# Conformer-style convolution block and MLP, then attention with gated FFN

A Trainium2 kernel in Tile, and a series of changes to it. Each change is traced through the code, then its result is given.

The kernel works on 256 tokens of 2048 channels: a normalised causal depthwise convolution module and a squared-ReLU MLP come first, then two attention branches and a gated FFN. Most weights stream by DMA into `wf` tiles in the order of `weights()`; `take` hands them out with a load ahead, and values are parted into high and low F32R tiles whose products TensorE accumulates in PSUM tiles. In the convolution each block of 128 channels goes to one of three queues, "dve", "pool" or "pe", and `taps` advances their generators between the input projections. Finished blocks are summed into `mean`; after `PILOT` blocks an estimate `pilot` is kept, `centre` subtracts it from each summed block and squares the result, and `into_var` adds the squares to `var`, the other half of the PSUM tile `both`. Tile derives the semaphores from the reads and writes of each tile and gives out the slots of a tag in the order of first writes.

## The inputs

The reference program's inputs, by name, type and shape:

~~~text
x: float32 [1, 256, 2048]
c: float32 [1, 2048]
norm1_g: float32 [1, 2048]
norm2_g: float32 [1, 2048]
mod_w: float32 [1, 2048, 12288]
mod_b: float32 [1, 12288]
mlp_w1: float32 [1, 2048, 8192]
mlp_w2: float32 [1, 8192, 2048]
conv_w_in: float32 [1, 2048, 4096]
conv_b_in: float32 [1, 4096]
conv_dw_w: float32 [1, 31, 2048]
conv_dw_b: float32 [1, 2048]
conv_ln_g: float32 [1, 2048]
conv_ln_b: float32 [1, 2048]
conv_w_out: float32 [1, 2048, 2048]
conv_b_out: float32 [1, 2048]
moba_w_qkv: float32 [0, 2048, 6144]
moba_q_g: float32 [0, 128]
moba_k_g: float32 [0, 128]
moba_w_o: float32 [0, 2048, 2048]
fox_w_in: float32 [0, 2048, 8208]
fox_b_f: float32 [0, 16]
fox_q_g: float32 [0, 128]
fox_k_g: float32 [0, 128]
fox_w_o: float32 [0, 2048, 2048]
c_2: float32 [1, 2048]
w_ada_2: float32 [1, 2048, 12288]
b_ada_2: float32 [1, 12288]
norm1_w_2: float32 [1, 2048]
w_in_2: float32 [1, 2048, 8704]
q_norm_w_2: float32 [1, 128]
k_norm_w_2: float32 [1, 128]
nat_rpb_2: float32 [1, 8, 15, 31]
w_oa_2: float32 [1, 1024, 2048]
w_ob_2: float32 [1, 1024, 2048]
w_out_2: float32 [1, 2048, 2048]
norm2_w_2: float32 [1, 2048]
w_ffn_gate_2: float32 [1, 2048, 5632]
w_ffn_up_2: float32 [1, 2048, 5632]
w_ffn_down_2: float32 [1, 5632, 2048]
final_w_2: float32 [2048]
~~~

## The kernel

This version passes the check below. Parts that the changes do not touch are left out, as marked.

~~~python
import math
from contextlib import ExitStack, contextmanager
import numpy as np
import concourse.bass as bass
import concourse.tile as tile
from concourse import mybir
F32 = mybir.dt.float32
F32R = mybir.dt.float32r
AF = mybir.ActivationFunctionType
ALU = mybir.AluOpType
AX = mybir.AxisListType
P = 128
D = 2048
KB = D // P
S = 256
HD = 128
GRID_W = 64
NA_ROWS = 8
NA_COLS = 16
CONV_W = 31
D_FF = 8192
D_FF2 = 5632
EPS = 1e-6
SCALE = HD ** -0.5
FF_GROUPS = (16, 14, 14)
AHEAD = 1
CONV_PACE = 1.1
FILL = 6
PILOT = 8
WOUT_PACE = 1.2
MLP_PACE = 0.64
MERGE_PACE = 1.5
FFN_PACE = 0.18
QKV_PACE = 0.3
EARLY = 6
SLICES = 8
NATIVE = (8, 11, 14)
PE_CONV = (4, 14, 15)
POOL_CONV = (1, 3, 5, 7, 9, 12)
NPROD = 8
NU = 7
PAD = 4
TAPS = 10
POOL_TAPS = 9
LAG = 2
RING = 6
QKV_ORDER = [8, 9, 10, 11, *range(8)] + [b + i for i in range(8) for b in (12, 20, 28)]
_VEC = [
# ... lines 49 to 51 left out
    ("final_w_2", 16), ("q_norm_w_2", 1), ("k_norm_w_2", 1), ("conv_dw_w", 16 * CONV_W),
    ("conv_pe_w", 32 * len(PE_CONV)),
]
VOFF = {}
# ... lines 56 to 59 left out
NVEC = _o
C_ID, C_COS, C_SIN, C_ROT, C_FLIP, C_MASK, C_REP, NCONST = 0, 128, 384, 640, 768, 896, 960, 992
class Builder:
    def __init__(self, ctx, tc, a):
        self.tc, self.nc, self.a = tc, tc.nc, a
        pool = lambda n, b, **k: ctx.enter_context(tc.tile_pool(name=n, bufs=b, **k))
# ... lines 66 to 74 left out
        self.between = None
        self.plan, self.ahead = self.weights(), []
    @contextmanager
    def in_order(self):
        block = self.nc.cur_bb.bb.instructions
        n = len(block)
        yield
        last = {}
        for i in block[n:]:
            if i.engine in last:
                self.tc.add_manual_dep(
                    i, last[i.engine],
                    mybir.DependencyInfo(mybir.DependencyClass.NoSync, mybir.DependencyReason.DATA),
                    reason="in_order")
            last[i.engine] = i.name
    def nm(self, s):
        self.n += 1
        return f"{s}_{self.n}"
    def t1(self, w=S):
        return self.tp.tile([P, w], F32, tag="t1", name=self.nm("t1"))
    def t2(self):
        return self.tp.tile([P, 2, S], F32, tag="t2", bufs=2, name=self.nm("t2"))
    def small(self, w=16):
        return self.tp.tile([P, w], F32, tag="sm", bufs=4, name=self.nm("sm"))
    def keep(self, shape, name):
        return self.big.tile(shape, F32, tag=name, name=name)
    def mmps(self):
        return self.ps.tile([P, 2 * S], F32, tag="mm", name=self.nm("mm"))
    def aux(self):
        return self.ps.tile([P, 2 * S], F32, tag="aux", bufs=3, name=self.nm("aux"))
    def vec(self, name, i=0, n=1):
        o = VOFF[name] + i
        return self.vecs[:, o:o + n]
    def split(self, hi, lo, src):
        self.nc.scalar.copy(hi, src)
        self.nc.vector.tensor_tensor(out=lo, in0=src, in1=hi, op=ALU.subtract)
    def weights(self):
        a = self.a
        out = []
        for j in range(EARLY, 16):
            out += [(a["conv_in"][16 + j], 16, j not in NATIVE), (a["conv_in"][j], 16)]
        out += [(a["conv_out"][j], 16, j >= 3) for j in range(16)]
        for g in range(4):
            out += [(a["w1"][g * 16 + j], 16) for j in range(16)]
            out += [(a["w2"][j][:, g * D:(g + 1) * D], 16) for j in range(16)]
        out += [(a["win"][b], 16) for b in QKV_ORDER]
        out += [(a["win"][b], 16) for b in (36, 52)]
        for j in range(16):
            if j < 15:
                out += [(a["win"][b + j + 1], 16) for b in (36, 52)]
            out.append((a["oab"][j], 16))
        out += [(a["wout"][j], 16) for j in range(16)]
        f0 = 0
        for n in FF_GROUPS:
            out += [((a["wg"] if j % 2 == 0 else a["wu"])[f0 + j // 2], 16) for j in range(2 * n)]
            out += [(a["wd"][j][:, f0 * P:(f0 + n) * P], n) for j in range(16)]
            f0 += n
        return out
    def take(self, ahead=AHEAD):
        self.ask(ahead + 1)
        return self.ahead.pop(0)
    def ask(self, n):
        while self.plan and len(self.ahead) < n:
            self.ahead.append(self.load_w(*self.plan.pop(0)))
    def load_w(self, src, nk=16, parted=True):
        w = self.wp.tile([P, nk, P], F32, tag="wf", name=self.nm("wf"))
        self.nc.sync.dma_start(out=w, in_=src.rearrange("p (k c) -> p k c", c=P))
        if not parted:
            return w
        parts = []
        for k0 in range(0, nk, 8):
            n = min(8, nk - k0)
            wh = self.sp.tile([P, n, P], F32R, tag="wh", name=self.nm("wh"))
            wl = self.sp.tile([P, n, P], F32R, tag="wl", name=self.nm("wl"))
            self.nc.scalar.copy(wh, w[:, k0:k0 + n, :])
            if self.between:
                self.between()
            self.nc.vector.tensor_tensor(out=wl, in0=w[:, k0:k0 + n, :], in1=wh, op=ALU.subtract)
            parts.append((wh, wl))
        return parts
    def mm(self, ps, w, k, x, first, last):
        wh, wl = w[k // 8]
        h, l = wh[:, k % 8, :], wl[:, k % 8, :]
        full = x.rearrange("p a t -> p (a t)")
        def main():
            self.nc.tensor.matmul(ps, lhsT=h, rhs=full, start=first, stop=last, skip_group_check=True)
        def corr():
            self.nc.tensor.matmul(ps[:, :S], lhsT=l, rhs=x[:, 0, :], start=False, stop=False, skip_group_check=True)
        if last:
            corr()
            main()
        else:
            main()
            corr()
    def mm_one(self, w, x, nk):
        ps = self.mmps()
        for k in range(nk):
            wh, wl = w[k // 8]
            h, l = wh[:, k % 8, :], wl[:, k % 8, :]
            for i, (a, b) in enumerate(((h, 0), (h, 1), (l, 0))):
                self.nc.tensor.matmul(ps[:, :S], lhsT=a, rhs=x[:, k, b], start=(k == 0 and i == 0),
                                      stop=(k == nk - 1 and i == 2))
        return ps
    def mm_group(self, ws, x, ks, xs=None):
        xs = xs or ks
        pss = [self.mmps() for _ in ws]
        for i, (k, kx) in enumerate(zip(ks, xs)):
            for ps, w in zip(pss, ws):
                self.mm(ps, w, k, x[:, kx], i == 0, i == len(ks) - 1)
        return pss
    def linear(self, n, x, nk, evict, step=None, lead=3):
        j = 0
        while j < n:
            g = lead if j == 0 else 1
            g = min(g, n - j)
            ws = [self.take() for i in range(g)]
            pss = self.mm_group(ws, x, list(range(nk)))
            for i in range(g):
                evict(j + i, pss[i])
                if step:
                    step()
            j += g
    def total(self, ps, bias=None, out=None):
        nc = self.nc
        tb = self.t1()
        s = self.t1() if out is None else out
        if bias is None:
            nc.scalar.copy(tb, ps[:, S:])
        else:
            nc.scalar.activation(tb, ps[:, S:], AF.Identity, bias=bias)
        nc.vector.tensor_tensor(out=s, in0=ps[:, :S], in1=tb, op=ALU.add)
        return s
    def mod_part(self, src, part, cvec, bias, out):
        nc = self.nc
        H = D // 2
        red = self.small()
        for half in range(2):
            acc = self.wp.tile([P, H], F32, tag="acc", bufs=1, name=self.nm("acc"))
            c0 = part * D + half * H
            for k in range(0, KB, 2):
                w = self.wp.tile([P, 2, H], F32, tag="wf", name=self.nm("wm"))
                nc.sync.dma_start(out=w, in_=src[k * P:(k + 2) * P, c0:c0 + H].rearrange("(k p) c -> p k c", p=P))
                for i in range(2):
                    if k + i == 0:
                        nc.vector.tensor_scalar_mul(acc, w[:, 0], cvec[:, 0:1])
                    else:
                        nc.vector.scalar_tensor_tensor(out=acc, in0=w[:, i], scalar=cvec[:, k + i:k + i + 1], in1=acc,
                                                       op0=ALU.mult, op1=ALU.add)
                yield
            for g in range(2):
                tr = self.aux()
                for j in range(4):
                    nc.tensor.transpose(tr[:, j * P:(j + 1) * P], acc[:, (4 * g + j) * P:(4 * g + j + 1) * P],
                                        self.ident)
                nc.vector.tensor_reduce(out=red[:, 8 * half + 4 * g:8 * half + 4 * g + 4],
# ... lines 230 to 232 left out
    def mod_part_pe(self, src, part, cpad, bias, out):
        nc = self.nc
        row = self.aux()
        for k in range(KB):
            w = self.wp.tile([P, D], F32, tag="wf", name=self.nm("wm"))
            nc.sync.dma_start(out=w, in_=src[k * P:(k + 1) * P, part * D:(part + 1) * D])
            for j in range(4):
                nc.tensor.matmul(row[32 * j:32 * j + 32, :], lhsT=cpad[:, k], rhs=w[:, j * 512:(j + 1) * 512],
                                 start=(k == 0), stop=(k == KB - 1), skip_group_check=True)
            yield
        rows = self.t2().rearrange("p a t -> p (a t)")
        nc.scalar.copy(rows, row)
        tr = self.aux()
        for b in range(4):
            nc.tensor.transpose(tr[:, b * P:(b + 1) * P], rows[:, b * P:(b + 1) * P], self.ident)
        nc.vector.tensor_tensor(out=out.rearrange("p (j b) -> p j b", j=4),
                                in0=tr.rearrange("p (b j c) -> p j b c", b=4, j=4)[:, :, :, 0],
                                in1=bias.rearrange("p (j b) -> p j b", j=4), op=ALU.add)
        yield
    def run(self, gen):
        for _ in gen:
            pass
    def pace(self, rate, wait=0):
        self.rate, self.due = rate, -wait * rate
    def step(self, n=None):
        self.due += self.rate if n is None else n
        while self.due >= 1 and self.jobs:
            self.due -= 1
            while self.jobs:
                try:
                    next(self.jobs[0])
                    break
                except StopIteration:
                    self.jobs.pop(0)
        if not self.jobs:
            self.due = 0.0
    def flush(self):
        while self.jobs:
            self.step(1)
    def advance(self):
        for g in list(self.stages):
            try:
                next(g)
            except StopIteration:
                self.stages.remove(g)
    def rstd(self, ps, out=None):
        nc = self.nc
        v, y, t = self.t1(), self.t1(), self.t1()
        nc.scalar.activation(y, ps, AF.Abs_reciprocal_sqrt, bias=self.eps)
        nc.vector.tensor_scalar_add(v, ps, EPS)
        nc.vector.tensor_tensor(out=t, in0=y, in1=y, op=ALU.mult)
        nc.vector.scalar_tensor_tensor(out=t, in0=t, scalar=-0.5, in1=v, op0=ALU.mult, op1=ALU.mult)
        r = self.t1() if out is None else out
        nc.vector.scalar_tensor_tensor(out=r, in0=t, scalar=1.5, in1=y, op0=ALU.add, op1=ALU.mult)
        return r
    def warm_rsqrt(self, src):
        d = self.small(1)
        self.nc.scalar.activation(d, src, AF.Abs_reciprocal_sqrt, scale=0.0, bias=self.eps)
    def square_sum(self, ps, src, j):
        nc = self.nc
        if j == 0:
            self.sqs = self.tp.tile([P, S], F32, tag="sqs", bufs=1, name=self.nm("sqs"))
            nc.scalar.activation(self.sqs, src, AF.Square)
            return
        sq = self.t1()
        nc.scalar.activation(sq, src, AF.Square)
        if j < KB - 1:
            nc.vector.tensor_tensor(out=self.sqs, in0=self.sqs, in1=sq, op=ALU.add)
        if j == KB - 2:
            nc.tensor.matmul(ps, lhsT=self.ones_d, rhs=self.sqs, start=True, stop=False)
        if j == KB - 1:
            nc.tensor.matmul(ps, lhsT=self.ones_d, rhs=sq, start=False, stop=True)
    def sq_into(self, ps, src, first, last, ones=None):
        sq = self.t1()
        self.nc.scalar.activation(sq, src, AF.Square)
        self.nc.tensor.matmul(ps, lhsT=self.ones_d if ones is None else ones, rhs=sq, start=first, stop=last)
    def norm_to(self, dst, ps, a, b):
        nc = self.nc
        r = self.rstd(ps)
        for kb in range(KB):
            h = self.t1()
            nc.vector.scalar_tensor_tensor(out=h, in0=self.x[:, kb], scalar=a[:, kb:kb + 1], in1=r,
                                           op0=ALU.mult, op1=ALU.mult)
            nc.scalar.activation(dst[:, kb, 0], h, AF.Identity, bias=b[:, kb:kb + 1])
            nc.vector.scalar_tensor_tensor(out=dst[:, kb, 1], in0=h, scalar=b[:, kb:kb + 1], in1=dst[:, kb, 0],
                                           op0=ALU.add, op1=ALU.subtract)
    def gain(self, name, sc, g):
        t = self.keep([P, 16], name)
        self.nc.vector.scalar_tensor_tensor(out=t, in0=sc, scalar=1.0, in1=g, op0=ALU.add, op1=ALU.mult)
        return t
    def actHL(self, tag):
        return self.big.tile([P, KB, 2, S], F32R, tag=tag, name=self.nm(tag))
# ... lines 325 to 338 left out
    def tokens_first(self, v, out):
        nc = self.nc
        tr = self.aux()
        for kb in range(2):
            nc.tensor.transpose(tr[:, kb * P:(kb + 1) * P], v[:, kb * P:(kb + 1) * P], self.ident)
        nc.scalar.copy(out, tr[:, :S])
    def attend(self, q, k, v, dst, bias=None):
# ... lines 346 to 372 left out
        for kb in range(2):
            for b in range(2):
                nc.tensor.transpose(tr[:, kb * S + b * P:kb * S + (b + 1) * P], p[:, b, kb * P:(kb + 1) * P], self.ident)
        pt = self.t2()
        nc.scalar.copy(pt.rearrange("p a t -> p (a t)"), tr)
        yield
        o = self.aux()
        for kb in range(2):
            nc.tensor.matmul(o[:, :S], lhsT=v[:, kb * P:(kb + 1) * P], rhs=pt[:, kb], start=(kb == 0), stop=(kb == 1))
        self.split(dst[:, 0], dst[:, 1], o[:, :S])
    def build(self):
# ... lines 384 to 396 left out
        mask = const[:, C_MASK:C_MASK + GRID_W]
        self.ones_d = self.keep([P, P], "ones_d")
        nc.vector.memset(self.ones_d, 1.0 / D)
        self.eps = self.keep([P, 1], "eps")
        nc.vector.memset(self.eps, EPS)
# ... lines 402 to 414 left out
        def mod_job_pe(i):
            return self.mod_part_pe(a["mod_w"], i - 2, cpad, self.vec("mod_b", i * 16, 16), mod(0, i))
        def mod_job(b, i):
            return self.mod_part(a["mod_w"] if b == 0 else a["w_ada"], i if b else i - 2, sc[:, b * 16:(b + 1) * 16],
                                 self.vec("mod_b" if b == 0 else "b_ada_2", i * 16, 16), mod(b, i))
        SH1, SC1, G1, SH2, SC2, G2 = range(6)
        front = self.big.tile([P, 2 * KB * S], F32, tag="uHL", name="front")
# ... lines 422 to 424 left out
        slots = self.big.tile([P, 4, D], F32, tag="m", name="slots")
        ring = [slots[:, n] for n in range(4)]
        ring += [front[:, KB * S + n * D:KB * S + (n + 1) * D] for n in range(RING - 4)]
        KS = KB // SLICES
        W = KS * P
        def load_mod(n):
            if n < 4 * SLICES:
                nc.sync.dma_start(out=ring[n % RING], in_=a["mod_a"][n // 4, n % 4])
        def load_early(s):
            out = []
            for c0, n in ((0, 8), (8, 4)):
                w = self.wp.tile([P, n * W], F32, tag="wf", name=self.nm("we"))
                nc.sync.dma_start(out=w, in_=a["cin0"][s][:, c0 * W:(c0 + n) * W])
                out += [w[:, q * W:(q + 4) * W] for q in range(0, n, 4)]
            return out
        def mod_slice(s):
            row = self.aux()
            for g in range(4):
                for i in range(4):
                    nc.tensor.matmul(row[32 * i:32 * i + 32, :], lhsT=cpad[:, 4 * g + i],
                                     rhs=ring[(4 * s + g) % RING][:, i * 512:(i + 1) * 512], start=(g == 0),
                                     stop=(g == 3), skip_group_check=True)
                load_mod(4 * s + g + RING)
            rows = self.t2().rearrange("p a t -> p (a t)")
            nc.scalar.copy(rows, row)
            return rows
        def scaled(s):
            for kb in range(s * KS, (s + 1) * KS):
                nc.vector.tensor_tensor(out=xn[:, kb], in0=x[:, kb], in1=r, op=ALU.mult)
        def h_slice(s, rows):
            tr = self.aux()
            for b in range(4):
                nc.tensor.matmul(tr[:, b:b + 1], lhsT=rows[:, b * P:(b + 1) * P], rhs=sel, start=(b == 0),
                                 stop=(b == 3), skip_group_check=True)
            k0 = s * KS
            scl, shf, av = mod(0, SC1)[:, k0:k0 + KS], mod(0, SH1)[:, k0:k0 + KS], a1[:, k0:k0 + KS]
# ... lines 461 to 469 left out
        def split_early(w):
            wh = self.sp.tile([P, 4, KS, P], F32R, tag="wh", name=self.nm("wh"))
            wl = self.sp.tile([P, 4, KS, P], F32R, tag="wl", name=self.nm("wl"))
            self.split(wh.rearrange("p c k n -> p (c k n)"), wl.rearrange("p c k n -> p (c k n)"), w)
            return wh, wl
        def early(s, q, part, cs=range(4)):
            wh, wl = part
            for c in cs:
                i, half = divmod(4 * q + c, 2)
                dst = pairs[i][:, half * S:(half + 1) * S]
                for kk in range(KS):
                    k = s * KS + kk
                    for n, (w, b) in enumerate(((wh, 0), (wh, 1), (wl, 0))):
                        nc.tensor.matmul(dst, lhsT=w[:, c, kk], rhs=h[:, k, b],
                                         start=(k == 0 and n == 0 and half == 0),
                                         stop=(k == KB - 1 and n == 2 and half == 1), skip_group_check=True)
        pairs = [self.mmps() for i in range(EARLY - 1)] + [self.aux()]
        for n in range(4):
            load_mod(n)
        we = load_early(0)
        nc.sync.dma_start(out=const[:, :late_c], in_=a["const"][:, :late_c])
        we1 = load_early(1)
        for n in range(4, RING):
            load_mod(n)
        st = self.aux()
        for kb in range(KB):
            self.square_sum(st[:, :S], x[:, kb], kb)
        r = self.rstd(st[:, :S], out=self.tp.tile([P, S], F32, tag="rs", bufs=1, name="rs"))
        scaled(0)
        rows = mod_slice(0)
        parts = [split_early(we[0])]
        h_slice(0, rows)
        parts += [split_early(we[1]), split_early(we[2])]
        scaled(1)
        wait = []
        queues = {"dve": [], "pool": [], "pe": []}
        live = {}
        clock = [0]
        late, summed, squares, centred = [], [], [], [0, 0]
        def into_mean(now):
            for due, i in [t for t in late if t[0] <= now]:
                late.remove((due, i))
                nc.tensor.matmul(mean[:, :S], lhsT=self.ones_d, rhs=co[:, i], start=not summed,
                                 stop=(len(summed) == KB - 1), skip_group_check=True)
                summed.append(i)
                if len(summed) == PILOT:
                    nc.scalar.activation(pilot, mean[:, :S], AF.Identity, scale=float(KB) / PILOT)
        def centre():
            if len(summed) < PILOT or centred[1] == len(summed):
                return
            i = summed[centred[1]]
            centred[1] += 1
            nc.vector.tensor_tensor(out=co[:, i], in0=co[:, i], in1=pilot, op=ALU.subtract)
            sq = self.t1()
            nc.scalar.activation(sq, co[:, i], AF.Square)
            squares.append(sq)
        def into_var():
            while squares:
                centred[0] += 1
                nc.tensor.matmul(var[:, :S], lhsT=self.ones_d, rhs=squares.pop(0), start=False,
                                 stop=(centred[0] == KB), skip_group_check=True)
        def tap(i, j):
            return self.vec("conv_dw_w", i * CONV_W + j)
        def done(i):
            late.append((clock[0] + LAG, i))
            del live[i % NU]
        def conv_pe(i, u):
            n = PE_CONV.index(i)
            wd, rep = wdiag[:, n % 2], reps[:, n % 2]
            wt = self.vec("conv_pe_w", 32 * n, 32)
            nc.vector.tensor_tensor(out=wd.rearrange("p (g c) -> p g c", c=32),
                                    in0=const[:, C_REP:C_REP + 32].unsqueeze(1).to_broadcast([P, 32, 32]),
                                    in1=wt.unsqueeze(2).to_broadcast([P, 32, 32]), op=ALU.mult)
            yield
            for gg in range(0, 4, 2):
                ps = self.mmps()
                for g in (gg, gg + 1):
                    for j in range(4):
                        nc.tensor.matmul(ps[32 * j:32 * j + 32, (g - gg) * S:(g - gg + 1) * S],
                                         lhsT=self.ident[:, 32 * g:32 * g + 32], rhs=u[:, PAD - j:PAD - j + S],
                                         start=(g == gg), stop=(g == gg + 1), skip_group_check=True)
                nc.scalar.copy(rep[:, gg * S:(gg + 2) * S], ps)
            yield
            acc = self.mmps()
            for q in range(8):
                for g in range(4):
                    w = wd[:, (8 * g + q) * 32:(8 * g + q + 1) * 32]
                    nc.tensor.matmul(acc[32 * g:32 * g + 32, 4 * q:S], lhsT=w,
                                     rhs=rep[:, g * S:(g + 1) * S - 4 * q], start=(q == 0), stop=(q == 7),
                                     skip_group_check=True)
            nc.scalar.activation(co[:, i], acc[:, :S], AF.Identity, bias=self.vec("conv_dw_b", i))
            done(i)
            yield
        def conv_pool(i, u):
            dst = co[:, i]
            nc.scalar.activation(dst, u[:, PAD:], AF.Identity, scale=tap(i, CONV_W - 1),
                                 bias=self.vec("conv_dw_b", i))
            for j in range(CONV_W - 2, -1, -1):
                s = CONV_W - 1 - j
                pr = prods[:, j % NPROD, :S - s]
                nc.scalar.activation(pr, u[:, PAD:PAD + S - s], AF.Identity, scale=tap(i, j))
                nc.gpsimd.tensor_tensor(out=dst[:, s:], in0=dst[:, s:], in1=pr, op=ALU.add)
                if j == 0:
                    done(i)
                yield
        def conv_dve(i, u):
            acc = self.mmps()[:, :S]
            nc.vector.tensor_scalar_mul(acc, u[:, PAD:], tap(i, CONV_W - 1))
            for j in range(CONV_W - 2, -1, -1):
                s = CONV_W - 1 - j
                nc.vector.scalar_tensor_tensor(out=acc[:, s:], in0=u[:, PAD:PAD + S - s], scalar=tap(i, j),
                                               in1=acc[:, s:], op0=ALU.mult, op1=ALU.add)
                if j == 0:
                    nc.scalar.activation(co[:, i], acc, AF.Identity, bias=self.vec("conv_dw_b", i))
                    done(i)
                yield
        def taps(**n):
            for name, count in n.items():
                q = queues[name]
                while q and count:
                    try:
                        next(q[0])
                        count -= 1
                    except StopIteration:
                        q.pop(0)
        def glu(i, a_ps, sg):
            while i % NU in live:
                taps(**{live[i % NU]: 1})
            u = us[:, i % NU]
            nc.vector.scalar_tensor_tensor(out=u[:, PAD:], in0=a_ps, scalar=self.vec("conv_b_in", i), in1=sg,
                                           op0=ALU.add, op1=ALU.mult)
            kind = "pe" if i in PE_CONV else "pool" if i in POOL_CONV else "dve"
            live[i % NU] = kind
            queues[kind].append({"pe": conv_pe, "pool": conv_pool, "dve": conv_dve}[kind](i, u))
        def early_glu(i):
            sg = self.t1()
            nc.scalar.activation(sg, pairs[i][:, :S], AF.Sigmoid, bias=self.vec("conv_b_in", i + 16))
            glu(i, pairs[i][:, S:], sg)
        for s in range(SLICES):
# ... lines 609 to 615 left out
            if more:
# ... lines 617 to 622 left out
                if s + 2 < SLICES:
                    scaled(s + 2)
                nxt.append(split_early(we1[2]))
                parts, we1 = nxt, we2
            else:
                room = self.big.tile([P, KB * S + NU * (PAD + S) + 8 * S], F32, tag="m", name="room")
# ... lines 629 to 633 left out
                prods = front[:, d0:d0 + NPROD * S].rearrange("p (n t) -> p n t", t=S)
                wdiag = front[:, d0 + NPROD * S:].rearrange("p (n t) -> p n t", t=4 * S)
                nc.vector.memset(us[:, :, :PAD], 0.0)
                early_glu(0)
                early_glu(1)
                early(s, 1, parts[1])
                early_glu(2)
                early_glu(3)
                early(s, 2, parts[2])
                w = self.take()
                early_glu(4)
                early_glu(5)
        self.jobs = [mod_job_pe(i) for i in (G1, SC2, SH2)]
        self.pace(CONV_PACE)
        both = self.aux()
        mean, var = both[:, :S], both[:, S:]
        pilot = self.tp.tile([P, S], F32, tag="rs", bufs=1, name="pilot")
        self.between = lambda: taps(dve=2)
        def turn():
            clock[0] += 1
            self.step()
            into_var()
            taps(dve=TAPS - 4, pool=POOL_TAPS, pe=1)
            into_mean(clock[0])
            centre()
            centre()
        for i in range(EARLY, KB):
            sg = self.t1()
            if i in NATIVE:
                ps = self.mmps()
                for k in range(KB):
                    nc.tensor.matmul(ps[:, :S], lhsT=w[:, k], rhs=xn[:, k], start=(k == 0), stop=(k == KB - 1))
            else:
                ps = self.mm_one(w, h, KB)
            w = self.take()
            turn()
            nc.scalar.activation(sg, ps[:, :S], AF.Sigmoid, bias=self.vec("conv_b_in", i + 16))
            ps = self.mm_one(w, h, KB)
            if i < KB - 1:
                w = self.take()
            turn()
            if i == KB - 1:
                first = [self.take(ahead=0)]
            glu(i, ps[:, :S], sg)
        self.between = None
        while any(queues.values()):
            clock[0] += 1
            taps(pe=1, dve=6, pool=4)
            self.step(1)
            into_mean(clock[0])
            into_var()
            centre()
            centre()
        into_mean(1 << 20)
        self.warm_rsqrt(sg[:, 0:1])
        while centred[0] < KB:
            into_var()
            centre()
            centre()
        dm = self.t1()
        nc.vector.scalar_tensor_tensor(out=dm, in0=pilot, scalar=-1.0, in1=mean, op0=ALU.mult, op1=ALU.add)
        d2 = self.t1()
        nc.vector.tensor_tensor(out=d2, in0=dm, in1=dm, op=ALU.mult)
        v = self.t1()
        nc.vector.tensor_tensor(out=v, in0=var, in1=d2, op=ALU.subtract)
        self.step(FILL)
        while len(self.jobs) > 2:
            self.step(1)
        r = self.rstd(v)
        for kb in range(KB):
            (nc.gpsimd if kb >= 10 else nc.vector).tensor_tensor(out=co[:, kb], in0=co[:, kb], in1=dm,
                                                                 op=ALU.subtract)
        self.pace(WOUT_PACE)
        s = self.actHL("uHL")
        def half(w, k0):
            wh = self.sp.tile([P, 8, P], F32R, tag="wh", name=self.nm("wh"))
            wl = self.sp.tile([P, 8, P], F32R, tag="wl", name=self.nm("wl"))
            self.split(wh, wl, w[:, k0:k0 + 8, :])
            return wh, wl
        ws = first + [self.take(), self.take(ahead=0)]
        parts = [half(ws[0], 0), half(ws[1], 0), half(ws[2], 0), half(ws[0], 8)]
        pss = [self.mmps() for i in range(3)]
        def product(i, part, k):
            h, l = part[0][:, k % 8, :], part[1][:, k % 8, :]
            for n, (w, b) in enumerate(((h, 0), (h, 1), (l, 0))):
                nc.tensor.matmul(pss[i][:, :S], lhsT=w, rhs=s[:, k, b], start=(k == 0 and n == 0),
                                 stop=(k == KB - 1 and n == 2))
        for kb in range(KB):
            nc.vector.tensor_tensor(out=co[:, kb], in0=co[:, kb], in1=r, op=ALU.mult)
            t = self.t1()
            nc.scalar.activation(t, co[:, kb], AF.Silu, scale=self.vec("conv_ln_g", kb),
                                 bias=self.vec("conv_ln_b", kb))
            self.split(s[:, kb, 0], s[:, kb, 1], t)
            if kb < 8:
                for i in range(3):
                    product(i, parts[i], kb)
            else:
                product(0, parts[3], kb)
                if kb == 9:
                    parts += [half(ws[1], 8), half(ws[2], 8)]
                for k in {9: (), 10: (8, 9), 11: (10, 11)}.get(kb, (kb,) if kb > 11 else ()):
                    for i in (1, 2):
                        product(i, parts[3 + i], k)
        def residual(j, ps, g, stat=None, part=None):
            if stat is not None and j == KB - 1:
                src = x[:, j]
                if part is not None:
# ... lines 741 to 753 left out
            nc.vector.scalar_tensor_tensor(out=x[:, j], in0=t, scalar=g[:, j:j + 1], in1=x[:, j],
                                           op0=ALU.mult, op1=ALU.add)
            if stat is not None:
                self.square_sum(stat, x[:, j], j)
        def partial(j, ps, part, first):
            if first:
                self.total(ps, out=part[:, j])
            else:
                t = self.total(ps)
                nc.vector.tensor_tensor(out=part[:, j], in0=part[:, j], in1=t, op=ALU.add)
        g1 = self.keep([P, 16], "g1")
        nc.vector.tensor_scalar_add(g1, mod(0, G1), 1.0)
        st = self.aux()
        for j in range(16):
            ps = pss[j] if j < 3 else self.mm_one(self.take(), s, KB)
            t = self.t1()
            nc.scalar.activation(t, ps[:, :S], AF.Identity, bias=self.vec("conv_b_out", j))
            nc.vector.scalar_tensor_tensor(out=x[:, j], in0=t, scalar=g1[:, j:j + 1], in1=x[:, j],
                                           op0=ALU.mult, op1=ALU.add)
            self.square_sum(st[:, :S], x[:, j], j)
            self.step()
            if j == 0:
                self.ask(1)
            if j == 2:
                pinned.close()
        self.flush()
        a2 = self.gain("a2", mod(0, SC2), self.vec("norm2_g", 0, 16))
        h = self.actHL("hHL")
        self.norm_to(h, st[:, :S], a2, mod(0, SH2))
        self.flush()
        self.jobs = [mod_job(0, G2)] + [mod_job(1, i) for i in (SC1, SH1, G1)]
        self.pace(MLP_PACE, 4)
        g2 = self.keep([P, 16], "g2")
        st = self.aux()
        ya = self.big.tile([P, KB, S], F32, tag="m", name="ya1")
        for g in range(4):
            u = self.actHL("uHL")
            def ev_up(j, ps, u=u):
                t, r, v = self.total(ps), self.t1(), self.t1()
                nc.scalar.activation(r, t, AF.Relu)
                nc.scalar.activation(v, r, AF.Square)
                self.split(u[:, j, 0], u[:, j, 1], v)
            self.linear(16, h, KB, ev_up, step=self.step,
                        lead=3 if g == 0 else 1)
            if g < 3:
                self.linear(16, u, KB, lambda j, ps, g=g: partial(j, ps, ya, g == 0), step=self.step, lead=1)
            else:
                self.flush()
                nc.vector.tensor_scalar_add(g2, mod(0, G2), 1.0)
# ... lines 803 to 807 left out
        NB = 8 * 6 * GRID_W
        att = self.big.tile([P, NB + 19 * S], F32, tag="m", name="att")
# ... lines 810 to 814 left out
        def build_bias():
            for hh in range(8):
                raw = self.t2().rearrange("p a t -> p (a t)")[:, :6 * GRID_W]
                for rl in range(2):
                    src = bass.AP(tensor=rpb.tensor, offset=(hh * 15 + 5 - rl) * 127, ap=[[1, 64], [127, 6], [1, 64]])
                    nc.sync.dma_start(out=raw[rl * 64:(rl + 1) * 64].rearrange("p (i c) -> p i c", i=6), in_=src)
                yield
                ps = self.aux()
                nc.tensor.matmul(ps[:, :6 * GRID_W], lhsT=self.flip, rhs=raw, start=True, stop=True)
                nc.vector.tensor_tensor(out=bias[:, hh], in0=ps[:, :6 * GRID_W].rearrange("p (i c) -> p i c", i=6),
                                        in1=mask.unsqueeze(1).to_broadcast([P, 6, GRID_W]), op=ALU.add)
        y = self.actHL("uHL")
        self.stages = [build_bias()]
        def value(t, out):
            self.tokens_first(t, out)
            yield
        def gqa(i):
            yield from self.attend(qg[:, i], kv[:, i // 4], kv[:, 2 + i // 4], y[:, i])
        def nat(t, i):
            v = vr[:, i % 3]
            self.tokens_first(t, v)
            bb = bias[:, i].rearrange("p i c -> p (i c)")
            yield from self.attend(qk[:, i % 2, 0], qk[:, i % 2, 1], v, y[:, 8 + i],
                                   bias=(bb[:, 2 * GRID_W:6 * GRID_W], bb[:, :4 * GRID_W]))
        def ev_qkv(j, ps):
            blk = QKV_ORDER[j]
            new = None
            if blk < 10:
                t = qg[:, blk] if blk < 8 else kv[:, blk - 8]
                self.total(ps, out=t)
                new = self.head_norm_rope(t, self.vec("q_norm_w_2" if blk < 8 else "k_norm_w_2"))
            elif blk < 12:
                new = value(self.total(ps), kv[:, blk - 8])
            elif blk < 28:
                n, i = (blk - 12) // 8, (blk - 12) % 8
                self.total(ps, out=qk[:, i % 2, n])
                if n:
                    new = gqa(i)
            else:
                new = nat(self.total(ps), blk - 28)
            self.advance()
            if new is not None:
                self.stages.append(new)
        self.jobs = [mod_job(1, SC2), mod_job(1, SH2)]
        self.pace(QKV_PACE)
        self.linear(len(QKV_ORDER), h, KB, ev_qkv, step=self.step)
        m = self.actHL("m")
        def gates(j):
            out = []
            for b in (36 + j, 52 + j):
                g = self.t1()
                nc.scalar.activation(g, self.total(self.mm_group([self.take()], h, list(range(16)))[0]),
                                     AF.Sigmoid)
                out.append(g)
                self.advance()
            return out
        nxt = gates(0)
        for j in range(16):
            sa, sb = nxt
            if j < 15:
                nxt = gates(j + 1)
            while self.stages:
                self.advance()
            w = self.take()
            oa = self.total(self.mm_group([w], y, list(range(8)))[0])
            nc.vector.tensor_tensor(out=sa, in0=sa, in1=oa, op=ALU.mult)
            ob = self.total(self.mm_group([w], y, list(range(8, 16)))[0])
            nc.vector.tensor_tensor(out=sb, in0=sb, in1=ob, op=ALU.mult)
            nc.vector.tensor_tensor(out=sa, in0=sa, in1=sb, op=ALU.add)
# ... lines 884 to 896 left out
        ya = self.big.tile([P, KB, S], F32, tag="m", name="ya2")
        f0 = 0
        for gi, n in enumerate(FF_GROUPS):
            u = self.actHL("uHL")
            tmp = {}
            def ev_ff(j, ps, u=u, tmp=tmp):
                t = self.total(ps)
                if j % 2 == 0:
                    g = self.t1()
                    nc.scalar.activation(g, t, AF.Silu)
                    tmp[j] = g
                else:
                    g = tmp.pop(j - 1)
                    v = self.t1()
                    nc.vector.tensor_tensor(out=v, in0=t, in1=g, op=ALU.mult)
                    self.split(u[:, j // 2, 0], u[:, j // 2, 1], v)
            self.linear(2 * n, h, KB, ev_ff,
                        step=self.step, lead=3 if gi == 0 else 1)
            if gi < 2:
                self.linear(16, u, n, lambda j, ps, gi=gi: partial(j, ps, ya, gi == 0), step=self.step, lead=1)
# ... lines 917 to 919 left out
                def ev_last(j, ps):
                    residual(j, ps, mod(1, G2), st[:, :S], ya)
                    if j < KB - 1:
                        nc.scalar.activation(ya[:, j], x[:, j], AF.Identity, scale=self.vec("final_w_2", j))
# ... lines 924 to 937 left out
def _constants():
# ... lines 939 to 955 left out
    c[:, C_REP:C_REP + 32] = np.tile(np.eye(32, dtype=f), (4, 1))
    c[:, C_MASK:C_MASK + GRID_W] = np.where((kc >= cs) & (kc < cs + NA_COLS), 0.0, -1e30)
    return c
def _blocks(w):
    k, n = w.shape
    return np.ascontiguousarray(w.reshape(k // P, P, n // P, P).transpose(2, 1, 0, 3)).reshape(n // P, P, k)
def _slices(w):
    n = D // SLICES
    v = w[:, :2 * D].reshape(4, 4, P, 2, SLICES, n)[:, :, :, ::-1]
    return np.ascontiguousarray(v.transpose(4, 0, 2, 1, 3, 5)).reshape(SLICES, 4, P, 8 * n)
def _early(blocks):
    order = [b + i for i in range(EARLY) for b in (KB, 0)]
    v = blocks[order].reshape(2 * EARLY, P, SLICES, KB // SLICES, P)
    return np.ascontiguousarray(v.transpose(2, 1, 0, 3, 4)).reshape(SLICES, P, -1)
def _packed_taps(w, b):
    v = np.pad(w[::-1, b * P:(b + 1) * P], ((0, 1), (0, 0)))
    return np.ascontiguousarray(v.reshape(8, 4, 4, 32).transpose(1, 3, 2, 0)).reshape(P, 32)
# ... lines 973 to 1005 left out
def kernel(**inputs):
# ... lines 1007 to 1011 left out
    for name, arr in arrays.items():
        a[name] = nc.dram_tensor(f"in_{name}_dram", arr.shape, mybir.dt.from_np(arr.dtype), kind="ExternalInput").ap()
    a["out"] = nc.dram_tensor("out_0_dram", (P, KB * S), F32, kind="ExternalOutput").ap()
# ... lines 1015 to 1020 left out
~~~

## The check

Each version is built for the chip and then run in the instruction-level simulator with its race detector on. The run must end, and the outputs must be finite and agree with the reference within bounds. A version can fail by a data race (a PSUM bank conflict among them), a semaphore race, a deadlock, NaN or inf, wrong values, a read of memory that it has not written, or a refusal by the build. The simulator fills memory that was never written with NaN and refuses most reads of bytes that still belong to an earlier tile. Tile gives a tile its slot at its first write; tiles of one tag take their slots in the order in which the code first writes them, while other ready work may be reordered; a deadlock over slots is found when the kernel is built.

## Change 1, to the kernel above

~~~diff
--- before.py
+++ after.py
@@ -682,14 +682,9 @@
             self.step(1)
             into_mean(clock[0])
             into_var()
-            centre()
-            centre()
         into_mean(1 << 20)
         self.warm_rsqrt(sg[:, 0:1])
-        while centred[0] < KB:
-            into_var()
-            centre()
-            centre()
+        into_var()
         dm = self.t1()
         nc.vector.scalar_tensor_tensor(out=dm, in0=pilot, scalar=-1.0, in1=mean, op0=ALU.mult, op1=ALU.add)
         d2 = self.t1()
~~~

The change removes the `centre()` calls from the drain loop and replaces the final catch-up loop with a single `into_var()`, leaving `centre` to `turn` alone. Two things are to be checked: whether the calls in `turn` subtract `pilot` from every block of `co` that later has `dm` subtracted, and whether `var` holds all sixteen squares, with its `stop` issued, when `v` reads it.

`turn` now holds the only calls of `centre`, two each, and the loop over `range(EARLY, KB)` makes 20 turns. `glu(14, ...)` follows turn 18, and `conv_pe` calls `done(i)` at its third `next`. Turns 19 and 20 give `pe=1` each, so block 14 finishes in the drain loop. `glu(15, ...)` follows turn 20. Counting the taps of all queues, `summed` has 11 blocks after turn 20; blocks 11 to 15 join it where no `centre` follows.

Those five blocks keep `pilot`. Later all 16 blocks of `co` have `dm`, which is `mean` minus `pilot`, subtracted, so these five end off by `pilot`.

Each centred block appends one `sq`, so `into_var` issues 11 matmuls and `centred[0]` ends at 11. The single last `into_var()` finds `squares` empty. `stop=(centred[0] == KB)` is never true; the Trainium skill, "PSUM — Partial Sum Buffer", gives `last_mm` no observable effect on hardware, and these matmuls carry `skip_group_check=True`, so that alone is harmless. But `v` lacks five of 16 squares, `rstd(v)` scales every block wrongly, and the error reaches `x` through `conv_out`.

Verdict: it gives wrong values.

Result: the version gave wrong values.

~~~text
output 0 (1, 256, 2048): relative error 1.140e-01 (under 2e-2 is asked for); farthest at (0, 26, 1031): -0.9726004600524902 for 0.026932772248983383
~~~

## Change 2, to the kernel above

~~~diff
--- before.py
+++ after.py
@@ -505,7 +505,7 @@
         queues = {"dve": [], "pool": [], "pe": []}
         live = {}
         clock = [0]
-        late, summed, squares, centred = [], [], [], [0, 0]
+        late, summed, squares, centred = [], [], [], [0]
         def into_mean(now):
             for due, i in [t for t in late if t[0] <= now]:
                 late.remove((due, i))
@@ -652,11 +652,8 @@
         def turn():
             clock[0] += 1
             self.step()
-            into_var()
             taps(dve=TAPS - 4, pool=POOL_TAPS, pe=1)
             into_mean(clock[0])
-            centre()
-            centre()
         for i in range(EARLY, KB):
             sg = self.t1()
             if i in NATIVE:
@@ -682,14 +679,9 @@
             self.step(1)
             into_mean(clock[0])
             into_var()
-            centre()
-            centre()
         into_mean(1 << 20)
         self.warm_rsqrt(sg[:, 0:1])
-        while centred[0] < KB:
-            into_var()
-            centre()
-            centre()
+        into_var()
         dm = self.t1()
         nc.vector.scalar_tensor_tensor(out=dm, in0=pilot, scalar=-1.0, in1=mean, op0=ALU.mult, op1=ALU.add)
         d2 = self.t1()
~~~

The change shortens `centred` to one counter, removes the `centre()` calls from `turn`, the drain loop and the final loop, and ends with one `into_var()`. Two things are to be checked: whether some remaining path subtracts `pilot` from each block of `co` and fills `squares`, and whether `into_var` writes `var` before `v` is computed from it.

`centre` is the only function that subtracts `pilot` from `co[:, i]`, and its `squares.append(sq)` is the only append to `squares`. The diff deletes all six of its calls: two in `turn`, two in the drain loop, two in the final loop. The `def` stays, and its `centred[1]` is never evaluated. So `squares` stays empty and every block keeps `pilot`.

`into_var` runs `while squares:`, so its body never executes, neither in the drain loop nor in the last call, and no matmul into `var` is issued. `both` is one `aux` tile of 512 columns. The matmuls of `into_mean` write columns 0 to 255; columns 256 to 511, which are `var`, have no writer. The `start` of the first `mean` matmul clears status bits over the bank, not data (the Trainium skill, "PSUM — Partial Sum Buffer").

`aux` has `bufs=3`, and `st`, `pairs[5]` and the `row` of `mod_slice` were drawn from it before `both`. `in0=var` in the computation of `v` therefore reads bytes of an earlier tile, which the simulator refuses; a chip would take stale numbers for a variance. The uncentred `co` would show only in the output, after this read.

Verdict: it reads memory that it has not written, or goes out of bounds.

Result: the version read memory that it had not written, or went out of bounds.

~~~text
RuntimeError: Attempt to read data for psum tensor aux_132_1223 (id: 24) accessed memory that's potentially conflicting with
  - aux_32_181 (line 104, 
~~~

## Change 3, to the kernel above

~~~diff
--- before.py
+++ after.py
@@ -652,11 +652,8 @@
         def turn():
             clock[0] += 1
             self.step()
-            into_var()
             taps(dve=TAPS - 4, pool=POOL_TAPS, pe=1)
             into_mean(clock[0])
-            centre()
-            centre()
         for i in range(EARLY, KB):
             sg = self.t1()
             if i in NATIVE:
@@ -664,11 +661,11 @@
                 for k in range(KB):
                     nc.tensor.matmul(ps[:, :S], lhsT=w[:, k], rhs=xn[:, k], start=(k == 0), stop=(k == KB - 1))
             else:
-                ps = self.mm_one(w, h, KB)
+                ps = self.mm_group([w], h, range(KB))[0]
             w = self.take()
             turn()
             nc.scalar.activation(sg, ps[:, :S], AF.Sigmoid, bias=self.vec("conv_b_in", i + 16))
-            ps = self.mm_one(w, h, KB)
+            ps = self.mm_group([w], h, range(KB))[0]
             if i < KB - 1:
                 w = self.take()
             turn()
~~~

The change computes the later input projections with `mm_group` instead of `mm_one`, and removes `into_var` and `centre` from `turn`. Two things are to be checked: whether the `ps[:, :S]` read by the sigmoid and `glu` contains every product that the result needs, and whether the drain and final loops centre all sixteen blocks and add their squares to `var` before `v` reads it.

`mm_group([w], h, range(KB))` takes one `mmps()` tile, the same number as `mm_one`, and calls `mm` for 16 values of `k`. `main` multiplies `wh` with both halves of `h[:, k]`: index 0 lands in `ps[:, :S]`, index 1 in `ps[:, S:]`. `corr` adds `wl` times index 0 to `ps[:, :S]`. The sigmoid and `glu` read `ps[:, :S]`, so of the three products of `mm_one` only `wh` times index 1 stays out. In the `actHL` layout, as `norm_to` fills it, index 1 is the remainder of the cast to F32R; the loss is one of precision, and no block or `k` is missing.

Each drain pass calls `into_var`, then `centre` twice, so `squares` never holds more than two tiles. Once the queues are empty, `into_mean(1 << 20)` brings `summed` to 16. `while centred[0] < KB` empties `squares` and centres up to two more per pass until `centred[0]` is 16, and that matmul carries `stop`.

The first `var` matmul has `start=False`. The one `start` of `mean` cleared the bits of the whole bank (the Trainium skill, "PSUM — Partial Sum Buffer"), so it overwrites and the other fifteen add, all before `v` reads.

Verdict: it passes the check.

Result: the version passed the check.
